# A change to a kernel

A Trainium2 kernel in Tile. Each change is traced through the code before it is run; then its result is given, and at the end why.

## The inputs

From the reference program:

~~~python
D_MODEL = 1024
BATCH = 1
SEQ = 1024
DEPTH = 2
GRID_W = 64
CTX_LEN = 256
N_EVEN = (DEPTH + 1) // 2
N_ODD = DEPTH // 2
D_FF = -(-8 * D_MODEL // (3 * 256)) * 256
RMS_EPS = 1e-6
FOURIER_CH = D_MODEL // 2
FOURIER_GROUPS = 4
FOURIER_GDIM = FOURIER_CH // FOURIER_GROUPS
HY_CH = D_MODEL - FOURIER_CH
HY_ORDER = 2
HY_SHORT = 3
HY_BANDS = 16
HY_EMB = 1 + 2 * HY_BANDS
HY_FILTER_HID = 64
HY_FAST_DECAY = 0.3
HY_SLOW_DECAY = 1.5
HY_DECAY_TARGET = 1e-2
AB_IN = FOURIER_CH + (HY_ORDER + 1) * HY_CH
NA_HEADS = 16
NA_HEAD_DIM = D_MODEL // NA_HEADS
NA_KH_MAX = 8
NA_KW = 16
NA_QCOLS = NA_KW
NA_KCOLS = 2 * NA_KW
kernel_name = "hybrid_fnet_hyena_natten_dit"
_drawn_inputs = setup_inputs
def setup_inputs(seed: int = 0) -> dict:
    key = jax.random.key(seed)
    ks = jax.random.split(key, 26)
    D = D_MODEL
    def nrm(k, shape, s):
        return jax.random.normal(k, shape, jnp.float32) * s
    return {
        "x": nrm(ks[0], (BATCH, SEQ, D), 1.0),
        "c": nrm(ks[1], (BATCH, D), 1.0),
        "ctx": nrm(ks[2], (BATCH, CTX_LEN, D), 1.0),
        "c_ctx": nrm(ks[3], (D,), 1.0),
        "ada_w": nrm(ks[4], (DEPTH, D, 6 * D), 0.5 * D ** -0.5),
        "ada_b": nrm(ks[5], (DEPTH, 6 * D), 0.02),
        "norm1_g": 1.0 + nrm(ks[6], (DEPTH, D), 0.02),
        "norm2_g": 1.0 + nrm(ks[7], (DEPTH, D), 0.02),
        "ffn_w_gate": nrm(ks[8], (DEPTH, D, D_FF), D ** -0.5),
        "ffn_w_up": nrm(ks[9], (DEPTH, D, D_FF), D ** -0.5),
        "ffn_w_down": nrm(ks[10], (DEPTH, D_FF, D), D_FF ** -0.5),
        "ab_w_in": nrm(ks[11], (N_EVEN, D, AB_IN), D ** -0.5),
        "ab_w_out": nrm(ks[12], (N_EVEN, FOURIER_CH + HY_CH, D), D ** -0.5),
        "hy_conv_w": nrm(ks[13], (N_EVEN, HY_SHORT, (HY_ORDER + 1) * HY_CH), HY_SHORT ** -0.5),
        "hy_conv_b": nrm(ks[14], (N_EVEN, (HY_ORDER + 1) * HY_CH), 0.02),
        "hy_f_w1": nrm(ks[15], (N_EVEN, HY_EMB, HY_FILTER_HID), HY_EMB ** -0.5),
        "hy_f_b1": nrm(ks[16], (N_EVEN, HY_FILTER_HID), 0.02),
        "hy_f_freq": 1.0 + nrm(ks[17], (N_EVEN, HY_FILTER_HID), 0.02),
        "hy_f_w2": nrm(ks[18], (N_EVEN, HY_FILTER_HID, HY_FILTER_HID), HY_FILTER_HID ** -0.5),
        "hy_f_b2": nrm(ks[19], (N_EVEN, HY_FILTER_HID), 0.02),
        "hy_f_w3": nrm(ks[20], (N_EVEN, HY_FILTER_HID, 2 * HY_ORDER * HY_CH), HY_FILTER_HID ** -0.5),
        "hy_bias": nrm(ks[21], (N_EVEN, HY_ORDER, HY_CH), 0.5),
        "na_w_qkv": nrm(ks[22], (N_ODD, D, 3 * D), D ** -0.5),
        "na_w_out": nrm(ks[23], (N_ODD, D, D), D ** -0.5),
        "na_rpb": nrm(ks[24], (N_ODD, NA_HEADS, 2 * NA_KH_MAX - 1, 2 * NA_KW - 1), 0.1),
        "final_g": 1.0 + nrm(ks[25], (D,), 0.02),
    }
def setup_inputs(seed=0):
    import zlib
    import numpy as np
    out = dict(_drawn_inputs(seed))
    spreads = {}
    factors = {'norm1_g': 8.0,
     'norm2_g': 6.653,
     'hy_conv_b': 8.0,
     'hy_f_w1': 3.333,
     'hy_f_b1': 8.0,
     'hy_f_freq': 8.0,
     'hy_f_w2': 2.947,
     'hy_f_b2': 8.0,
     'hy_f_w3': 3.165,
     'na_rpb': 8.0,
     'final_g': 2.813}
    for name, (base, spread) in spreads.items():
        noise = np.random.default_rng([zlib.crc32(name.encode()), seed]).standard_normal(out[name].shape)
        drawn = base * np.exp(spread * noise) if base else spread * noise
        out[name] = __import__('jax').numpy.asarray(drawn.astype(out[name].dtype))
    for name, factor in factors.items():
        out[name] = (out[name] * factor).astype(out[name].dtype)
    return out
~~~

## The kernel

This version passes the check below. Parts that the changes do not touch are left out, as marked.

~~~python
import math
from contextlib import ExitStack
import numpy as np
import concourse.bass as bass
import concourse.tile as tile
from concourse import mybir
from concourse.masks import make_identity
F32 = mybir.dt.float32
F32R = mybir.dt.float32r
F16 = mybir.dt.float16
AF = mybir.ActivationFunctionType
ALU = mybir.AluOpType
AX = mybir.AxisListType.X
MUL, ADD, SUB, MAX, MIN = ALU.mult, ALU.add, ALU.subtract, ALU.max, ALU.min
P = 128
D = 1024
KB = D // P
LAT = 1024
CTX = 256
NFB = 22
HC = 512
NEG = -1.0e30
# ... lines 23 to 39 left out
def _lin(a, b, n):
    f = np.float32
    st = (np.arange(n, dtype=f) * f(1.0 / (n - 1))).astype(f)
# ... lines 43 to 51 left out
    nb = H // P
# ... lines 53 to 60 left out
    lo = math.log(1e-2) / 1.5
    hi = math.log(1e-2) / 0.3
# ... lines 63 to 90 left out
        for j, part in enumerate(_parts16(m)):
# ... lines 92 to 97 left out
    nb = H // P
# ... lines 99 to 103 left out
def make_consts():
# ... lines 105 to 114 left out
    _, c, s, _ = fourier_consts(LAT)
    fc = np.zeros((2, 4, 2, P, 512), np.float32)
    for i, m in enumerate((c, s)):
        for j, part in enumerate(_hilo(m)):
            fc[i, :, j] = part.reshape(4, P, 512)
    out["fc_l"] = fc
    _, c, s, _ = fourier_consts(CTX)
    fc = np.zeros((3, 2, P, 256), np.float32)
    for j in range(2):
        ch, sh = _hilo(c)[j], _hilo(s)[j]
# ... lines 125 to 131 left out
        h, lo = _hilo(g)
# ... lines 133 to 149 left out
    def ap(self, part, b, pc):
        if pc > 2:
            return self.t[(part, b, 1)][:, (pc - 3) * 256:(pc - 2) * 256]
        return self.t[(part, b, pc)]
class Builder:
    def __init__(self, ctx, tc, a, out, taps=None, stop=None):
# ... lines 156 to 159 left out
        self.p4 = ent(tc.tile_pool(name="p4", bufs=20))
        self.p2 = ent(tc.tile_pool(name="p2", bufs=35))
        self.pg = ent(tc.tile_pool(name="pg", bufs=4))
        self.pt = ent(tc.tile_pool(name="pt", bufs=6))
        self.pko = ent(tc.tile_pool(name="pk", bufs=4))
        self.pw = ent(tc.tile_pool(name="pw", bufs=2))
        self.pp = ent(tc.tile_pool(name="pp", bufs=6, space=bass.MemoryType.PSUM))
# ... lines 167 to 169 left out
        self.banks = 8
        self.sq = {}
    def nm(self, s):
        self.k += 1
        return f"{s}_{self.k}"
    def S4(self, dt=F32, w=1024):
        return self.p4.tile([P, w], dt, tag="s4", name=self.nm("s4"))
    def S2(self, dt=F32, w=512):
        return self.p2.tile([P, w], dt, tag="s2", name=self.nm("s2"))
    def G(self, dt=F32, w=512):
        return self.pg.tile([P, w], dt, tag="g", name=self.nm("g"))
    def T(self, dt=F32, w=512):
        self.tk = (getattr(self, "tk", 0) + 1) % 8
        if self.tk >= 6 and self.banks == 8 and not hasattr(self, "od"):
            return self.TK(dt, w)
        return self.pt.tile([P, w], dt, tag="t", name=self.nm("t"))
    def TK(self, dt=F32, w=512):
        return self.pko.tile([P, w], dt, tag="tk", name=self.nm("tk"))
    def PS(self):
        self.pk = (self.pk + 1) % self.banks
        return self.PQ() if self.pk >= 6 else self.pp.tile([P, 512], F32, tag="ps", name=self.nm("ps"))
    def PQ(self):
        return self.pq.tile([P, 512], F32, tag="pq", name=self.nm("pq"))
    def C(self, w, dt=F32, p=P):
        return self.cp.tile([p, w], dt, name=self.nm("c"), tag=self.nm("ct"))
    def DR(self, shape):
# ... lines 196 to 201 stand in the diff
        if self.taps is not None and name in self.taps:
            if ap.dtype != F32:
                ap = ap.bitcast(F32)
            self.nc.sync.dma_start(self.taps[name], ap)
    def mm(self, o, l, r, st, sp):
        self.nc.tensor.matmul(o, l, r, start=st, stop=sp)
    def split(self, src, hi, lo, pool=False):
        nc = self.nc
# ... lines 210 to 217 stand in the diff
            hi = self.pw.tile([P, 1024], F32R, tag="wh", name=self.nm("wh"))
            lo = self.pw.tile([P, 1024], F32R, tag="wl", name=self.nm("wl"))
        self.ld(st.rearrange("p (n k) -> p n k", n=4) if cut else st[:, :w], src)
        self.split(st[:, :w], hi[:, :w], lo[:, :w])
        return hi, lo
    def mat(self, w, dt=F32R):
        self.mk ^= 1
        return self.pw.tile([P, w], dt, tag=("wh", "wl")[self.mk], name=self.nm("mat"))
    def cmat(self, w, src, view=None, small=False):
        if small:
            st, m = self.S2(F16), self.S2(F32R, w)
            self.ld(view(st[:, :w]) if view else st[:, :w], src)
            self.nc.scalar.copy(m, st[:, :w])
            return m
        st = self.pw.tile([P, w], F16, tag="ws", name=self.nm("cs"))
        self.ld(view(st) if view else st, src)
        m = self.mat(w)
        self.nc.scalar.copy(m, st)
        return m
    def lin(self, wh, wl, off, ks, x, pcs, view=lambda x: x):
        acc = {pc: self.PS() for pc in pcs}
        n = len(ks)
        for i, kb in enumerate(ks):
            sl = slice(off + i * P, off + (i + 1) * P)
            for w, part in ((wh, 0), (wh, 1), (wl, 0)):
                for pc in pcs:
                    self.mm(acc[pc][:, :WID[pc]], w[:, sl], view(x.ap(part, kb, pc)),
                            i == 0 and w is wh and part == 0, i == n - 1 and w is wl)
        return acc
    def new_act(self, pcs=PCS, wide=True, blocks=range(KB)):
        act = Act()
        for pc in (0, 1):
            for b in blocks if pc in pcs else ():
                if wide:
                    t = self.S4(F32R)
# ... lines 253 to 267 left out
        self.ident = self.C(P)
        make_identity(nc, self.ident)
        self.ones = self.C(P)
        nc.vector.memset(self.ones, 1.0)
        self.eps = self.C(1)
# ... lines 273 to 282 left out
    def load_cond(self, conds=(0, 1), wide=True):
        self.cond = []
        for nme in [("c", "c_ctx")[i] for i in conds]:
            t = self.S4() if wide else None
            t = [t[:, :512], t[:, 512:]] if wide else [self.S2(), self.S2()]
            for j, x in enumerate(t):
                self.ld(x, self.a[nme][:, j * 512:(j + 1) * 512].partition_broadcast(P))
                self.nc.scalar.activation(x, x, AF.Silu)
            self.cond.append(t)
    def ada_group(self, l, m, conds, where):
        nc, a = self.nc, self.a
        for nb in range(m * 8, m * 8 + 8):
            if where == "s2":
                st = [self.S2(), self.S2()]
                for j in (0, 1):
                    self.ld(st[j], a["ada_w"][l, nb, :, j * 512:(j + 1) * 512])
            else:
                t = self.mat(1024, F32) if where == "mat" else self.pw.tile([P, 1024], F32, tag="ws",
                                                                            name=self.nm("aw"))
                self.ld(t, a["ada_w"][l, nb])
                st = [t[:, :512], t[:, 512:]]
            for c in reversed(conds):
                half = self.pt.tile([P, 2], F32, tag="ah", name=self.nm("ah"))
                for j in (0, 1):
                    o = st[j] if c == 0 else self.T()
                    nc.vector.tensor_tensor_reduce(o, st[j], self.cond[c][j], 1.0, 0.0, MUL, ADD,
                                                   half[:, j:j + 1])
                nc.vector.tensor_tensor(self.ada[(l, c)][:, nb:nb + 1], half[:, 0:1], half[:, 1:2], ADD)
            yield
        sl = slice(m * 8, m * 8 + 8)
        for c in conds:
            t = self.ada[(l, c)]
            nc.vector.tensor_tensor(t[:, sl], t[:, sl], self.adab[:, l * 48 + m * 8:l * 48 + m * 8 + 8], ADD)
            if m in (1, 4):
                g = (0 if m == 1 else 2) + l
                nc.vector.scalar_tensor_tensor(t[:, sl], t[:, sl], 1.0, self.gs[:, g * 8:g * 8 + 8], op0=ADD, op1=MUL)
    def ada_col(self, l, pc, m, b):
        return self.ada[(l, 1 if pc == 2 else 0)][:, m * 8 + b:m * 8 + b + 1]
    def square(self, x, b, pc):
        nc = self.nc
        w = WID[pc]
        t = self.TK()
# ... lines 325 to 330 left out
    def squares_pool(self, x, w):
        nc = self.nc
        for b in range(KB):
            nc.scalar.activation(x[b], x[b], AF.Square)
            if b % 4:
                nc.gpsimd.tensor_tensor(x[b & 4], x[b & 4], x[b], ADD)
        return [x[0][:, :w], x[4][:, :w]]
    def rms(self, pc):
# ... lines 339 to 361 stand in the diff
        w = WID[pc]
        sh, sc = self.ada_col(l, pc, m, b), self.ada_col(l, pc, m + 1, b)
        t = self.T()
        nc.vector.scalar_tensor_tensor(t[:, :w], x[b], sc, r[:, :w], op0=MUL, op1=MUL)
        hi, lo = act.ap(0, b, pc), act.ap(1, b, pc)
        nc.scalar.activation(hi, t[:, :w], AF.Identity, bias=sh)
        nc.vector.scalar_tensor_tensor(lo, t[:, :w], sh, hi.bitcast(F32), op0=ADD, op1=SUB)
    def norm(self, h, pcs, l, m, act):
        rs = [self.rms(pc) for pc in pcs]
        for pc, r in zip(pcs, rs):
            for b in range(KB):
                self.norm_block({b: h.ap(0, b, pc)}, b, pc, l, m, act, r)
    def filter_mlp(self):
        nc, a = self.nc, self.a
        z = self.S4(F32, 640)[:66]
        self.ld(z, a["zf"])
        w1 = self.T(F32, P)[:66]
        self.ld(w1, a["w1f"])
        w2 = self.T(F32, P)
# ... lines 381 to 385 left out
        for layer, w in enumerate((w1, w2)):
            s = self.S4(F32, 640)
            for c0, cw in ((0, 512), (512, 128)):
                ps = self.PS()
# ... lines 390 to 392 left out
            n = self.S4(F32, 640)
            nc.vector.tensor_scalar(n, s, 1.0 / (2.0 * math.pi), 12582912.0, op0=MUL, op1=ADD)
            nc.vector.tensor_scalar(n, n, 12582912.0, None, op0=SUB)
            for cst in (6.28125, 0.0019350051879882812, 3.019916050561733e-07):
                nc.vector.scalar_tensor_tensor(s, n, -cst, s, op0=MUL, op1=ADD)
            self.clamp = nc.vector.tensor_scalar(s, s, 3.1415925, -3.1415925, op0=MIN, op1=MAX).ins
# ... lines 399 to 417 left out
    def filter_raw(self, sq, raws):
        nc, a = self.nc, self.a
        nb = 4 if sq == "l" else 1
        w3, st = {}, []
# ... lines 422 to 458 left out
    def filter_spectrum(self, sq, o, raw):
        nc, a = self.nc, self.a
        nb = 4 if sq == "l" else 1
        acc = self.S2()
# ... lines 463 to 492 left out
        for i in (0, 1, 2, 3):
            cls, eo = i % 2, i // 2
            accs = [self.PS() for _ in range(nb)]
# ... lines 496 to 540 left out
        ps = self.PS()
# ... lines 542 to 555 left out
        for pc in (0, 1, 2):
# ... lines 557 to 573 left out
        for nb in order:
# ... lines 575 to 602 left out
    def hy_forward(self, sq, o):
        nc, a = self.nc, self.a
        PS, T = (self.PS, self.T) if sq == "l" else (self.PQ, self.T)
        nb = 4 if sq == "l" else 1
# ... lines 607 to 620 left out
        for cls in (0, 1):
            for fb in range(nb):
# ... lines 623 to 643 left out
                for kind, (x0, x1, op) in enumerate((((c, fr), (s, g), SUB), ((c, g), (s, fr2), ADD))):
# ... lines 645 to 648 left out
                    if nb == 4:
                        key = (kind, cls, fb // 2)
# ... lines 651 to 658 left out
    def hy_inverse(self, sq, o, y):
        nc, a = self.nc, self.a
        PS, T = (self.PS, self.T) if sq == "l" else (self.PQ, self.T)
        nb = 4 if sq == "l" else 1
# ... lines 663 to 667 left out
        for h in range(H // hw):
# ... lines 669 to 675 left out
            def product(part, fi, i, fb, cb):
                kind, cls = (0, i) if i < 2 else (1, i - 2)
                cs = slice(cb * P, (cb + 1) * P)
                for f in range(fb, min(fb + 2, nb)):
                    m = ms[(i, fb)][:, (f % 2) * 512:(f % 2) * 512 + 512]
                    if nb == 4:
                        yh, yl = (q[:, (f % 2) * 512:(f % 2) * 512 + 512][:, cs] for q in Y[(kind, cls, f // 2)])
                        first, last = fi == 0 and f == 0, fi == 1 and f == nb - 1
                        sl = slice(part * 256, part * 256 + 256)
                    else:
                        yh, yl = (q[:, cs] for q in Y[(kind, cls, 0)])
                        first, last = fi == 0 and part == 0, fi == 1 and part == 1
# ... lines 688 to 703 left out
            for cb in range(4):
# ... lines 705 to 714 left out
                k1, r1 = kap[:, cb:cb + 1], rn[:, cb:cb + 1]
# ... lines 716 to 738 left out
    def fourier(self, sq, y):
        nc, a = self.nc, self.a
        PS, T = (self.PS, self.T) if sq == "l" else (self.PQ, self.T)
        nb = 4 if sq == "l" else 1
# ... lines 743 to 766 left out
        for g in range(4):
# ... lines 768 to 846 left out
            raw = self.S4() if sq == "l" else self.S2()
# ... lines 848 to 860 left out
        ps = PS()
        self.mm(ps[:, 0:4], cgf, q, True, True)
        nc.vector.tensor_copy(mid, ps[:, 0:4])
        for g in range(4):
            nc.vector.tensor_copy(raws[g][:, H:H + 1], mid[:, g:g + 1])
            for pc in ((0, 1) if sq == "l" else (2,)):
                src = raws[g][:, 512 * pc:512 * pc + 512] if sq == "l" else raws[g][:, :256]
                self.split(src, y.ap(0, g, pc), y.ap(1, g, pc))
    def out_proj(self, wname, y, groups, h, l, m, after):
        nc, a = self.nc, self.a
        todo = [nb for pcs in groups for nb in range(KB)]
        ready = []
        def fetch():
            if todo:
                ready.append(self.weights(a[wname][todo.pop(0)]))
        fetch()
        for pcs in groups:
            for nb in range(KB):
                wh, wl = ready.pop(0)
                fetch()
                acc = self.lin(wh, wl, 0, range(KB), y, pcs)
                for pc in pcs:
                    w = WID[pc]
                    t = h.ap(0, nb, pc)
                    nc.vector.scalar_tensor_tensor(t, acc[pc][:, :w], self.ada_col(l, pc, m, nb), t, op0=MUL, op1=ADD)
                    self.square(t, nb, pc)
            after(pcs)
    def pair(self, key, wide):
        if wide:
            t = self.S4(F32R)
            t = (t[:, :512], t[:, 512:])
        else:
            t = (self.S2(F32R), self.S2(F32R))
        self.X[key] = t
        return t
    def wino_first(self, h, l, m, r):
        nc = self.nc
        self.X, self.raw = {}, {}
        for j in range(4):
            for b in (j, j + 4):
# ... lines 901 to 938 stand in the diff
            st.append(self.pw.tile([P, 1024], F32, tag="ws", name=self.nm("ws")))
            self.ld(st[-1], x)
        wh = self.pw.tile([P, 1024], F32R, tag="wh", name=self.nm("wh"))
        wl = self.pw.tile([P, 1024], F32R, tag="wl", name=self.nm("wl"))
# ... lines 943 to 950 stand in the diff
        nc.vector.tensor_tensor(s1, a21, a22, ADD)
        nc.vector.tensor_tensor(s2, s1, a11, SUB)
        op("S2", s2)
        op("S1", s1)
        s3, s4 = self.T(), self.T()
        nc.vector.tensor_tensor(s3, a11, a21, SUB)
        op("S3", s3)
# ... lines 958 to 964 stand in the diff
            for j in range(4):
                (wh, wl), (xh, xl) = w[a], self.X[(b, j)]
                sl = slice(j * P, (j + 1) * P)
                for x, y in ((wh, xh), (wh, xl), (wl, xh)):
                    nc.tensor.matmul(ps, x[:, sl], y, start=first and j == 0 and x is wh and y is xh,
                                     stop=j == 3 and x is wl, skip_group_check=True)
        def snap(ps):
            t = tile()
            nc.scalar.copy(t, ps)
            return t
        pa = self.PS()
        prod(pa, "A11", "B11", True)
        c11 = snap(pa)
        yield
        pc = self.PS()
        prod(pc, "A12", "B21", True)
        nc.vector.tensor_tensor(c11, pc, c11, ADD)
        yield
        prod(pa, "S2", "T2", False)
        c12 = snap(pa)
        yield
        pb = self.PS()
        prod(pb, "S1", "T1", True)
        yield
        prod(pa, "S3", "T3", False)
        c22 = snap(pa)
        nc.vector.tensor_tensor(c22, pb, c22, ADD)
        yield
        prod(pa, "A22", "T4", False)
        yield
        prod(pb, "S4", "B22", False)
# ... lines 996 to 1019 stand in the diff
                x = up[(r, c)]
                nc.vector.tensor_tensor(g, x, g, MUL)
                self.ldr(hidd[2 * i + r][:, c * 512:(c + 1) * 512], g)
# ... lines 1023 to 1042 stand in the diff
            gate = dict(self.res)
            for k in ((0, 0), (1, 1), (0, 1)):
                nc.scalar.activation(gate[k], gate[k], AF.Silu)
            t = self.G()
            nc.scalar.activation(t, gate[(1, 0)], AF.Silu)
# ... lines 1048 to 1062 stand in the diff
                    if pc == 2:
                        t = self.S2(F32R)
                        hi, lo = t[:, :256], t[:, 256:]
                    elif fb < 20 if pc == 0 else fb >= (10 if l == 0 else 7):
                        t = self.S4(F32R)
# ... lines 1068 to 1074 stand in the diff
                    hid.put(1, fb, pc, lo)
            for nb in range(KB):
                acc = {pc: self.PS() for pc in pcs}
                for pc in pcs:
# ... lines 1079 to 1092 stand in the diff
                        sl = slice(i * P, (i + 1) * P)
                        for x, part in ((wh, 0), (wh, 1), (wl, 0)):
                            for pc in pcs:
                                self.mm(acc[pc][:, :WID[pc]], x[:, sl], hid.ap(part, kb, pc),
                                        kb == 0 and x is wh and part == 0, kb == NFB - 1 and x is wl)
                for pc in pcs:
                    w = WID[pc]
# ... lines 1100 to 1107 stand in the diff
        self.vd = self.DR([10 * P, D])
        mx = self.C(20)
        for tbs in ((0, 1, 2, 3), (4, 5, 6, 7, 8, 9)):
            for ch in range(2):
                acc = {tb: self.PS() for tb in tbs}
                for kp in range(4):
                    wh, wl = self.weights(a["wv"][ch, kp])
                    for tb in tbs:
                        pc, off = (2, (tb - 8) * P) if tb >= 8 else (tb // 4, (tb % 4) * P)
                        for j in (0, 1):
# ... lines 1118 to 1122 left out
                            self.mm(acc[tb], xl, h, False, kb == KB - 1)
                for tb in tbs:
                    t = self.T()
                    nc.scalar.copy(t, acc[tb])
# ... lines 1127 to 1134 left out
        nc.vector.reciprocal(m1, m2)
        nc.vector.tensor_scalar(self.vs, m1, 8192.0, None, op0=MUL)
        nc.vector.tensor_scalar(self.vsi, m2, 1.0 / 8192.0, None, op0=MUL)
    def attn_prep(self, pr, u):
        nc, a = self.nc, self.a
        kk = [self.S4(F32R), self.S4(F32R)]
        kc = self.S2(F32R)
        qs, vt = {}, []
        def lin(wh, wl, pc, acc, view=lambda x: x):
            acc[pc] = self.PQ()
# ... lines 1145 to 1151 left out
        def value(c):
            st = self.T()
            w = 512 if c < 4 else 256
            if c < 4:
                src = self.vd[0:LAT].rearrange("(g r w) c -> r w g c", g=4, r=4)
# ... lines 1157 to 1168 left out
        acc = {}
        wk = self.aw
        for pc in (0, 1, 2):
# ... lines 1172 to 1184 left out
        for pc in (0, 1):
# ... lines 1186 to 1202 left out
    def attn_load(self, pr):
        qs, kk, kc, vt = self.prep[pr]
        for hf in (0, 1):
            osb = {}
            for hd in (0, 1):
                for c0 in (0, 2):
                    yield self.attn_item(pr * 2 + hd, hd, hf, c0, qs[(hd, hf)], kk[hd], kc[:, hd * 256:hd * 256 + 256], vt,
                                         osb, pr if hd == 1 and c0 == 2 else None)
    def attention(self, u, fill):
        self.prep = {}
        self.od = [[self.DR([P, LAT]) for _ in range(2)] for _ in range(8)]
        self.banks = 6
# ... lines 1215 to 1219 left out
        for k in range(64 + ahead):
            it = next(load, None)
            if it is not None:
                items.append(it)
            for stage in range(3):
                i = k - ahead - stage
                if 0 <= i < 64:
                    next(items[i], None)
                while done < (k * 3 + stage + 5) * n / 24:
                    done += next(prep)
        for it in items[-2:]:
            for _ in it:
                pass
        self.banks = 8
        for _ in prep:
            pass
    def attn_item(self, head, hd, hf, c0, qs, kk, kc, vt, osb, out):
        nc, a = self.nc, self.a
        rlo = 4 * hf
        bias, loc = [], []
# ... lines 1240 to 1246 stand in the diff
            for part in (0, 1):
                self.mm(pctx[:, i * 256:i * 256 + 256], q[part], kc, part == 0, part == 1)
        for i in (0, 1):
            c = c0 + i
            q = [t[:, c * P:(c + 1) * P] for t in qs]
            ps = self.PS()
            for part in (0, 1):
                kv = kk.rearrange("p (r w) -> p r w", w=64)[:, rlo:rlo + 12, KSTART[c]:KSTART[c] + 32]
                self.mm(ps[:, :384], q[part], kv, part == 0, part == 1)
            loc.append(ps)
        yield
        st = self.pt.tile([P, 16], F32, tag="st", name=self.nm("st"))
        cm, mx, nm, s1, s2, rv = (st[:, 2 * i:2 * i + 2] for i in range(6))
        nc.vector.tensor_reduce(cm, pctx.rearrange("p (i k) -> p i k", i=2), axis=AX, op=MAX)
        for i in (0, 1):
            nc.vector.tensor_tensor_reduce(bias[i], loc[i][:, :384], bias[i], 1.0, cm[:, i:i + 1], ADD, MAX,
                                           mx[:, i:i + 1])
        nc.vector.tensor_scalar(nm, mx, -1.0, None, op0=MUL)
        pc = self.T()
        for i in (0, 1):
            nc.scalar.activation(bias[i], bias[i], AF.Exp, bias=nm[:, i:i + 1], accum_out=s1[:, i:i + 1])
            nc.scalar.activation(pc[:, i * 256:i * 256 + 256], pctx[:, i * 256:i * 256 + 256], AF.Exp,
                                 bias=nm[:, i:i + 1], accum_out=s2[:, i:i + 1])
        nc.vector.tensor_tensor(s1, s1, s2, ADD)
        nc.vector.reciprocal(rv, s1)
        pts = []
        for src, n in ((pc, 4), (bias[0], 3), (bias[1], 3)):
            ps = self.PS()
            for j in range(n):
                nc.tensor.transpose(ps[:, j * P:(j + 1) * P], src[:, j * P:(j + 1) * P], self.ident)
            t = self.S2(F16, 1024)
            w = n * P
            nc.scalar.copy(t[:, :w], ps[:, :w])
            nc.vector.tensor_tensor(t[:, 512:512 + w], ps[:, :w], t[:, :w], SUB)
            pts.append(t)
        yield
        o = self.PS()
# ... lines 1284 to 1312 left out
        ps = self.PS()
# ... lines 1314 to 1317 left out
        nc.vector.scalar_tensor_tensor(ol, ps, self.vsi, oh.bitcast(F32), op0=MUL, op1=SUB)
# ... lines 1319 to 1329 left out
        tiles = []
# ... lines 1331 to 1335 left out
    def run(self):
# ... lines 1337 to 1348 left out
        xs, rs = {}, {}
# ... lines 1350 to 1389 left out
        for i, _ in enumerate(fr):
# ... lines 1391 to 1398 left out
        for i, _ in enumerate(sp):
# ... lines 1400 to 1415 left out
        for _ in filt:
            pass
        self.banks = 6
# ... lines 1419 to 1429 left out
        def every(g, n):
            for i, _ in enumerate(g):
                if i % n == n - 1:
                    next(cc, None)
# ... lines 1434 to 1436 left out
        y.t.update(self.new_act(pcs=(0, 1), wide=False, blocks=range(4, 8)).t)
        fl = self.fourier("l", y)
        for i, _ in enumerate(self.hy_inverse("l", 1, y)):
            if i % 2: next(cc, None)
            if i in (4, 12):
                next(fl)
        drain(cc)
        self.banks = 8
        drain(fl)
        self.banks = 6
# ... lines 1447 to 1451 left out
        def load_h(pcs):
            for pc in pcs:
                for b, t in enumerate(self.load_x(pc)):
                    h.put(0, b, pc, t)
        uf = Act()
        hs0 = [self.DR([P, 1280]) for _ in range(KB)]
        hs1 = [self.DR([P, 1280]) for _ in range(KB)]
        def spill(h, hs, pcs):
            for pc in pcs:
                for b in range(KB):
                    self.ldr(hs[b][:, pc * 512:pc * 512 + WID[pc]], h.ap(0, b, pc))
        rest = []
        def after1(pcs):
            spill(h, hs0, pcs)
            if 0 in pcs:
                uf.t.update(self.new_act(pcs=(2,)).t)
                rs = [self.rms(pc) for pc in pcs]
# ... lines 1469 to 1475 stand in the diff
        self.out_proj("w_out", y, [(2, 0), (1,)], h, 0, 2, after1)
        for b in range(8):
            self.tap(f"h1_{b}", h.ap(0, b, 0))
        u1 = Act()
# ... lines 1480 to 1492 stand in the diff
        self.values(u1)
        h2, o, h4 = Act(), Act(), Act()
        def load_o(b, pcs):
            for part in (0, 1):
                if 0 in pcs:
                    t = self.S4(F32R)
# ... lines 1499 to 1511 stand in the diff
        def first_part(pc):
            for nb in range(KB):
                wh, wl = self.weights(a["w_out2"][nb, :, :768], 768)
                acc = self.PQ()
                for kb in range(6):
                    if pc == 0 and nb == 0:
                        load_o(kb, (0,))
                        yield 1
                    if pc == 0 and nb == 2:
                        load_o(kb, (1,))
                    if kb == 2:
                        load_h2(nb, pc)
                    for w, part in ((wh, 0), (wh, 1), (wl, 0)):
                        self.mm(acc, w[:, kb * P:(kb + 1) * P], by_row(o.ap(part, kb, pc)),
                                kb == 0 and w is wh and part == 0, kb == 5 and w is wl)
                    yield 0.5
                add_h(nb, pc, acc)
        self.attention(u1, first_part(0))
        for b in (6, 7):
            load_o(b, (0, 1))
        def last_part(pc):
            for i in (0, 1):
                wh, wl = self.weights(a["w_out2"][4 * i:4 * i + 4, :, 768:].rearrange("n p k -> p n k"), 1024, True)
                for j in range(4):
                    acc = self.lin(wh, wl, j * 256, (6, 7), o, (pc,), by_row)
                    add_h(4 * i + j, pc, acc[pc])
# ... lines 1538 to 1546 stand in the diff
            w = WID[pc]
            n = 1024 // w
            for b0 in range(0, KB, n):
                t = self.S4()
                for j in range(n):
                    b = b0 + j
                    nc.vector.scalar_tensor_tensor(t[:, j * w:(j + 1) * w], h4.ap(0, b, pc), self.gs[:, 32 + b:33 + b],
                                                   r[:, :w], op0=MUL, op1=MUL)
                self.ld(self.out[b0:b0 + n, :, OFF[pc]:OFF[pc] + w].rearrange("b p t -> p b t"),
                        t.rearrange("p (b t) -> p b t", b=n))
# ... lines 1557 to 1563 stand in the diff
    o["x_t"] = f["x"][0].T.reshape(KB, P, LAT)
    o["ctx_t"] = f["ctx"][0].T.reshape(4, 2, P, CTX).transpose(0, 2, 1, 3).reshape(4, P, 512)
    o["c"] = f["c"].reshape(1, D)
    o["c_ctx"] = f["c_ctx"].reshape(1, D)
    o["ada_w"] = f["ada_w"].transpose(0, 2, 1).reshape(2, 48, P, D)
    o["ada_b"] = f["ada_b"].reshape(96, P).T
    gs = np.concatenate([f["norm1_g"].reshape(16, P), f["norm2_g"].reshape(16, P), f["final_g"].reshape(8, P)])
    o["gs"] = gs.T
# ... lines 1572 to 1577 left out
    o["gate"] = np.stack([wblk(f["ffn_w_gate"][l]) for l in range(2)])
    o["up"] = np.stack([wblk(f["ffn_w_up"][l]) for l in range(2)])
    o["down"] = np.stack([w.reshape(NFB, P, KB, P).transpose(1, 2, 0, 3).reshape(P, KB, NFB * P)
                          for w in f["ffn_w_down"]])
    qkv = f["na_w_qkv"][0]
    o["wq"] = wblk(qkv[:, :D])
    o["wk"] = wblk(qkv[:, D:2 * D])
    o["wv"] = qkv[:, 2 * D:].reshape(4, 2, P, 2, 512).transpose(3, 0, 2, 1, 4).reshape(2, 4, P, 1024)
# ... lines 1586 to 1595 left out
    o["skip"] = f["hy_bias"][0].reshape(8, P).T
    rpb = f["na_rpb"][0]
    bias = np.full((16, 2, 4, P, 384), NEG, np.float32)
    for hf in range(2):
        for r in range(8):
            row = 8 * hf + r
            rs = min(max(row - 4, 0), 8)
            for c in range(4):
                for w in range(16):
                    qc = 16 * c + w
                    ws = min(max(qc - 8, 0), 48)
# ... lines 1607 to 1629 left out
~~~

## The check

Each version is built for the chip and then run in the instruction-level simulator with its race detector on. The run must end, and the outputs must be finite and agree with the reference within bounds. A version can fail by a data race, a semaphore race, a deadlock, NaN or inf, wrong values, a read of memory that it has not written, or a refusal by the build. The simulator fills memory that was never written with NaN and refuses most reads of bytes that still belong to an earlier tile. Tile gives a tile its slot at its first write; tiles of one tag take their slots in the order in which the code first writes them, while other ready work may be reordered; a deadlock over slots is found when the kernel is built.

## Change 1, to the kernel above

~~~diff
--- before.py
+++ after.py
@@ -196,6 +196,8 @@
         return self.dr.tile(shape, F32, name=self.nm("d"), tag=self.nm("dt"))
     def ld(self, out, in_):
         self.nc.sync.dma_start(out, in_)
+    def lda(self, out, in_):
+        self.nc.scalar.dma_start(out, in_)
     def ldr(self, out, in_):
         self.nc.gpsimd.dma_start(out, in_)
     def tap(self, name, ap):
@@ -210,8 +212,8 @@
         self.last_hi = nc.scalar.copy(hi, src).ins
         eng = nc.gpsimd if pool else nc.vector
         eng.tensor_tensor(lo, src, hi.bitcast(F32), SUB)
-    def weights(self, src, w=1024, cut=False, keep=None):
-        st = self.pw.tile([P, 1024], F32, tag="ws", name=self.nm("ws"))
+    def weights(self, src, w=1024, cut=False, keep=None, wide=False):
+        st = self.S4() if wide else self.pw.tile([P, 1024], F32, tag="ws", name=self.nm("ws"))
         if keep:
             hi, lo = keep
         else:
@@ -339,23 +341,11 @@
         return self.rms_rest(self.sq.pop(pc), WID[pc], self.T())
     def rms_rest(self, accs, w, out):
         nc = self.nc
-        n = w // P
-        bank = self.PS if self.banks == 8 else self.PQ
-        ps = bank()
-        for j in range(n):
-            for i, acc in enumerate(accs):
-                self.mm(ps[:, 2 * j:2 * j + 1], acc[:, j * P:(j + 1) * P], self.ones[:, 0:1], i == 0,
-                        i == len(accs) - 1)
-        r = self.pt.tile([P, 4], F32, tag="rs", name=self.nm("rs"))
-        nc.scalar.activation(r[:, :n], ps[:, :2 * n].rearrange("p (j t) -> p j t", t=2)[:, :, 0], AF.Sqrt,
-                             scale=1.0 / D, bias=self.eps)
-        self.recip = nc.vector.reciprocal(r[:, :n], r[:, :n]).ins
-        dg = self.T()
-        for j in range(n):
-            nc.scalar.mul(dg[:, j * P:(j + 1) * P], self.ident, r[:, j:j + 1])
-        ps = bank()
-        self.mm(ps[:, :w], self.ones, dg[:, :w], True, True)
-        nc.scalar.copy(out[:, :w], ps[:, :w])
+        ps = self.PS() if self.banks == 8 else self.PQ()
+        for i, acc in enumerate(accs):
+            self.mm(ps[:, :w], self.ones, acc, i == 0, i == len(accs) - 1)
+        nc.scalar.activation(out[:, :w], ps[:, :w], AF.Sqrt, scale=1.0 / D, bias=self.eps)
+        self.recip = nc.vector.reciprocal(out[:, :w], out[:, :w]).ins
         return out
     def norm_block(self, x, b, pc, l, m, act, r):
         nc = self.nc
@@ -901,38 +891,48 @@
                 t = self.S2()
                 sh, sc = self.ada_col(l, 0, m, b), self.ada_col(l, 0, m + 1, b)
                 nc.vector.scalar_tensor_tensor(t, h.ap(0, b, 0), sc, r, op0=MUL, op1=MUL)
-                hi, lo = self.pair(("B11" if b < 4 else "B21", j), False)
+                hi, lo = self.pair(("B11" if b < 4 else "B21", j), l == 0)
                 nc.scalar.activation(hi, t, AF.Identity, bias=sh)
                 nc.vector.scalar_tensor_tensor(lo, t, sh, hi.bitcast(F32), op0=ADD, op1=SUB)
                 self.raw[b] = t
+                yield
     def wino_second(self, h, l, m, r):
         nc = self.nc
         dsh = self.C(4)
         ad = self.ada[(l, 0)]
         nc.vector.tensor_tensor(dsh, ad[:, m * 8 + 4:m * 8 + 8], ad[:, m * 8:m * 8 + 4], SUB)
+        def out(key, j, src):
+            hi, lo = self.pair((key, j), l == 1 or len(self.X) < 17)
+            nc.scalar.copy(hi, src)
+            nc.vector.tensor_tensor(lo, src, hi.bitcast(F32), SUB)
+        ts = []
         for j in range(4):
-            t12, t22 = self.T(), self.T()
+            sh = self.ada_col(l, 1, m, j + 4)
+            t12, t22 = self.S2(), self.S2()
             for b, t in ((j, t12), (j + 4, t22)):
                 nc.vector.scalar_tensor_tensor(t, h.ap(0, b, 1), self.ada_col(l, 1, m + 1, b), r, op0=MUL, op1=MUL)
-            sh = self.ada_col(l, 1, m, j + 4)
             t11, t21 = self.raw.pop(j), self.raw.pop(j + 4)
-            def out(key, src):
-                hi, lo = self.pair((key, j), True)
-                nc.scalar.copy(hi, src)
-                nc.vector.tensor_tensor(lo, src, hi.bitcast(F32), SUB)
             nc.vector.tensor_tensor(t11, t12, t11, SUB)
             t2 = self.T()
             nc.vector.scalar_tensor_tensor(t2, t22, sh, t11, op0=ADD, op1=SUB)
-            out("T2", t2)
-            out("T1", t11)
+            out("T2", j, t2)
+            nc.vector.scalar_tensor_tensor(t21, t21, sh, t2, op0=ADD, op1=SUB)
+            ts.append((t11, t12, t22, t21))
+            yield
+        for j in range(4):
+            out("T1", j, ts[j][0])
+            yield
+        for j in range(4):
+            t11, t12, t22, t21 = ts[j]
+            sh = self.ada_col(l, 1, m, j + 4)
             nc.vector.scalar_tensor_tensor(t12, t22, dsh[:, j:j + 1], t12, op0=ADD, op1=SUB)
-            out("T3", t12)
-            nc.vector.scalar_tensor_tensor(t21, t21, sh, t2, op0=ADD, op1=SUB)
-            out("T4", t21)
-            hi, lo = self.pair(("B22", j), True)
+            out("T3", j, t12)
+            out("T4", j, t21)
+            hi, lo = self.pair(("B22", j), l == 1 or len(self.X) < 17)
             nc.scalar.activation(hi, t22, AF.Identity, bias=sh)
             nc.vector.scalar_tensor_tensor(lo, t22, sh, hi.bitcast(F32), op0=ADD, op1=SUB)
-    def wino_weights(self, src):
+            yield
+    def wino_weights(self, src, early=False):
         nc = self.nc
         st = []
         for x in src:
@@ -943,8 +943,9 @@
         self.split(st[0], wh, wl)
         a11, a12, a21, a22 = (t[:, c:c + 512] for t in st for c in (0, 512))
         w = {"A11": (wh[:, :512], wl[:, :512]), "A12": (wh[:, 512:], wl[:, 512:])}
+        yield w
         def op(key, x):
-            hi, lo = self.T(F32R) if key == "S4" else self.S2(F32R), self.S2(F32R)
+            hi, lo = self.T(F32R) if key == "S4" else self.S2(F32R), self.T(F32R) if key == "S2" and early else self.S2(F32R)
             self.split(x, hi, lo)
             w[key] = (hi, lo)
         s1, s2 = self.T(), self.T()
@@ -958,7 +959,7 @@
         op("A22", a22)
         nc.vector.tensor_tensor(s4, a12, s2, SUB)
         op("S4", s4)
-        return w
+        yield w
     def wino_steps(self, w, tile):
         nc = self.nc
         def prod(ps, a, b, first):
@@ -996,24 +997,24 @@
         nc.vector.tensor_tensor(c12, pb, c12, ADD)
         self.res = {(0, 0): c11, (0, 1): c12, (1, 1): c22, (1, 0): pa}
         yield
-    def ffn(self, l, u, h, hs, groups, second, after):
+    def ffn(self, l, u, h, hs, groups, second, after, keep=None):
         nc, a = self.nc, self.a
         hidd = [self.DR([P, 1280]) for _ in range(NFB)]
         todo = iter(())
         if u is not None:
-            self.load_cond()
-            todo = (x for m in (0, 1) for x in self.ada_group(1, m, (0, 1), "ws"))
             for fb in range(NFB):
-                gh, gl = self.weights(a["gate"][l, fb])
-                uh, ul = self.weights(a["up"][l, fb])
+                gh, gl = self.weights(a["gate"][l, fb], wide=True)
+                uh, ul = self.weights(a["up"][l, fb], wide=True)
                 ga = self.lin(gh, gl, 0, range(KB), u, (2,))[2]
                 ua = self.lin(uh, ul, 0, range(KB), u, (2,))[2]
                 t = self.T()
                 nc.scalar.activation(t[:, :256], ga[:, :256], AF.Silu)
                 nc.vector.tensor_tensor(t[:, :256], ua[:, :256], t[:, :256], MUL)
                 self.ldr(hidd[fb][:, 1024:], t[:, :256])
-                next(todo, None)
-        second()
+                if fb >= 2:
+                    next(second, None)
+            self.load_cond()
+            todo = (x for m in range(6) for x in self.ada_group(1, m, (0, 1) if m < 2 else (0,), "ws"))
         def finish(i, gate):
             up = self.res
             for (r, c), g in gate.items():
@@ -1023,20 +1024,31 @@
         def take(g, n):
             for _ in range(n):
                 next(g, None)
+        def pair_of(i):
+            return [self.wino_weights([a[n][l, 2 * i], a[n][l, 2 * i + 1]]) for n in ("gate", "up")]
         prev = None
         for i in range(NFB // 2 + 1):
             g = None
             if i < NFB // 2:
-                wg = self.wino_weights([a["gate"][l, 2 * i], a["gate"][l, 2 * i + 1]])
-                g = self.wino_steps(wg, self.G)
+                wg, wu = pair_of(i)
+                w = next(wg)
+                if i == 0:
+                    next(wu)
+                    for k, _ in enumerate(second):
+                        if k == 4:
+                            next(wg)
+                if i or l == 0:
+                    next(wg)
+                g = self.wino_steps(w, self.G)
                 take(g, 1)
             if prev is not None:
                 take(prev[0], 2)
                 finish(i - 1, prev[1])
             if g is None:
                 break
-            wu = self.wino_weights([a["up"][l, 2 * i], a["up"][l, 2 * i + 1]])
-            up = self.wino_steps(wu, self.TK)
+            if i:
+                next(wu)
+            up = self.wino_steps(next(wu), self.TK)
             take(g, 4)
             take(up, 1)
             take(g, 2)
@@ -1048,15 +1060,12 @@
             gate[(1, 0)] = t
             take(up, 4)
             prev = (up, gate)
-        self.down(l, hidd, hs, h, groups, after)
-    def down(self, l, hidd, hs, h, groups, after):
+            take(todo, 5)
+        self.down(l, hidd, hs, h, groups, after, keep)
+    def down(self, l, hidd, hs, h, groups, after, keep):
         nc, a = self.nc, self.a
         for pcs in groups:
             hid = Act()
-            todo = iter(())
-            if l == 0 and 0 in pcs:
-                self.load_cond((0,), False)
-                todo = (x for m in range(2, 6) for x in self.ada_group(1, m, (0,), "ws"))
             for fb in range(NFB):
                 for pc in pcs:
                     w = WID[pc]
@@ -1068,7 +1077,7 @@
                         hi, lo = t[:, :512], t[:, 512:]
                     else:
                         hi, lo = self.S2(F32R), self.S2(F32R)
-                    self.ld(lo.bitcast(F32), hidd[fb][:, pc * 512:pc * 512 + w])
+                    self.ldr(lo.bitcast(F32), hidd[fb][:, pc * 512:pc * 512 + w])
                     nc.scalar.copy(hi, lo.bitcast(F32))
                     nc.vector.tensor_tensor(lo, lo.bitcast(F32), hi.bitcast(F32), SUB)
                     hid.put(0, fb, pc, hi)
@@ -1079,14 +1088,13 @@
                     if pc < 2 or nb % 2 == 0:
                         t = self.S2()
                         if pc < 2:
-                            self.ld(t, hs[nb][:, pc * 512:pc * 512 + 512])
+                            self.ldr(t, hs[nb][:, pc * 512:pc * 512 + 512])
                             h.put(0, nb, pc, t)
                         else:
                             for k in (0, 1):
-                                self.ld(t[:, k * 256:k * 256 + 256], hs[nb + k][:, 1024:])
+                                self.ldr(t[:, k * 256:k * 256 + 256], hs[nb + k][:, 1024:])
                                 h.put(0, nb + k, 2, t[:, k * 256:k * 256 + 256])
                 for ks in KCH:
-                    next(todo, None)
                     w = len(ks) * P
                     wh, wl = self.weights(a["down"][l, :, nb, ks[0] * P:ks[0] * P + w], w)
                     for i, kb in enumerate(ks):
@@ -1100,8 +1108,8 @@
                     t = h.ap(0, nb, pc)
                     nc.vector.scalar_tensor_tensor(t, acc[pc][:, :w], self.ada_col(l, pc, 5, nb), t, op0=MUL, op1=ADD)
                     self.square(t, nb, pc)
-            for _ in todo:
-                pass
+                    if l == 0 and pc < 2:
+                        self.lda(keep[nb][:, pc * 512:pc * 512 + 512], t)
             after(pcs)
     def values(self, u):
         nc, a = self.nc, self.a
@@ -1240,7 +1248,7 @@
         pctx = self.PS()
         for i in (0, 1):
             c = c0 + i
-            b = self.S2(F32, 384)
+            b = self.G(F32, 384)
             self.ld(b, a["bias"][head, hf, c])
             bias.append(b)
             q = [t[:, c * P:(c + 1) * P] for t in qs]
@@ -1469,7 +1477,8 @@
                 for b in range(KB):
                     self.norm_block({b: h.ap(0, b, 2)}, b, 2, 0, 3, uf, rs[0])
                 load_h((1,))
-                self.wino_first(h, 0, 3, rs[1])
+                for _ in self.wino_first(h, 0, 3, rs[1]):
+                    pass
             else:
                 rest.append(self.rms(1))
         load_h((2, 0))
@@ -1480,13 +1489,9 @@
         hd = [self.DR([P, LAT]) for _ in range(KB)]
         def after2(pcs):
             u1.t.update(self.new_act(pcs=pcs).t)
-            for pc in pcs:
-                for b in range(KB):
-                    if pc < 2:
-                        self.ld(hd[b][:, pc * 512:pc * 512 + 512], h3.ap(0, b, pc))
             self.norm(h3, pcs, 1, 0, u1)
         h3 = Act()
-        self.ffn(0, uf, h3, hs0, [(0,), (1,), (2,)], lambda: self.wino_second(h, 0, 3, rest.pop()), after2)
+        self.ffn(0, uf, h3, hs0, [(0,), (1,), (2,)], (x for r in rest for x in self.wino_second(h, 0, 3, r)), after2, hd)
         for b in range(8):
             self.tap(f"h2_{b}", h.ap(0, b, 0))
         pass
@@ -1499,13 +1504,13 @@
                     o.put(part, b, 0, t[:, :512])
                     o.put(part, b, 1, t[:, 512:])
                 for pc in pcs:
-                    self.ld(o.ap(part, b, pc).bitcast(F32), self.od[b][part][:, pc * 512:pc * 512 + 512])
+                    self.ldr(o.ap(part, b, pc).bitcast(F32), self.od[b][part][:, pc * 512:pc * 512 + 512])
         def add_h(nb, pc, acc):
             t = h2.ap(0, nb, pc)
             nc.vector.scalar_tensor_tensor(t, acc, self.ada_col(1, pc, 2, nb), t, op0=MUL, op1=ADD)
         def load_h2(nb, pc):
             t = self.S2()
-            self.ld(t, hd[nb][:, pc * 512:pc * 512 + 512])
+            self.ldr(t, hd[nb][:, pc * 512:pc * 512 + 512])
             h2.put(0, nb, pc, t)
         def by_row(x):
             return x.rearrange("p (h r c) -> p r h c", r=8, h=4)
@@ -1538,9 +1543,10 @@
                     self.square(h2.ap(0, 4 * i + j, pc), 4 * i + j, pc)
         last_part(0)
         spill(h2, hs1, (0,))
-        self.wino_first(h2, 1, 3, self.rms(0))
-        for _ in first_part(1):
-            pass
+        first = self.wino_first(h2, 1, 3, self.rms(0))
+        for i, _ in enumerate(first_part(1)):
+            if i % 3 == 1:
+                next(first, None)
         last_part(1)
         spill(h2, hs1, (1,))
         def scale_out(pc, r):
@@ -1557,7 +1563,7 @@
         def after4(pcs):
             scale_out(pcs[0], self.rms(pcs[0]))
         r1 = self.rms(1)
-        self.ffn(1, None, h4, hs1, [(0,), (1,)], lambda: self.wino_second(h2, 1, 3, r1), after4)
+        self.ffn(1, None, h4, hs1, [(0,), (1,)], self.wino_second(h2, 1, 3, r1), after4)
 def host_layout(i):
     f = {k: np.asarray(v) for k, v in i.items()}
     o = {}
~~~

### Trace

1. Hunks in order.
- `lda`: a DMA helper on the scalar queue.
- `weights(wide=)`: staging from tag `s4` (20 slots) instead of `ws`.
- `rms_rest`: one matmul of `self.ones` over the whole `acc` into one bank, Sqrt and reciprocal on `out`; tag `rs`, `dg` and one bank dropped.
- `wino_first` and `wino_second`: generators; pair widths move between `s4` and `s2`; `t12`, `t22` move from `T` to `s2` (35 slots).
- `wino_weights`: generator with two yields; `early` flag.
- `ffn`: wide staging, `second` interleaved, `load_cond` and `todo` moved, new order of weights.
- `down`: loads via `ldr`, `todo` gone, `lda` to `keep`.
- Attention bias: tag `g` (4 slots).
- Callers: drained or interleaved generators, `hd` passed as `keep`, `ldr` loads.

2. `rms_rest`. Old: column sums per 128 tokens, then a diagonal and a broadcast. New: `self.mm(ps[:, :w], self.ones, acc, ...)`. All-ones 128x128 stationary gives, in each partition, the column sum over partitions, so `out[:, t]` is the same norm in every partition. At w=512 this is one full 2 KiB bank, which is legal. `start` is only on the first `acc`, `stop` on the last. Sqrt goes PSUM to SBUF with `bias=self.eps`, and the reciprocal is in place on fp32. For pc 2, w is 256: is `acc` 256 wide? `squares_pool` returns `x[0][:, :w]`, so it is. The list made by `square` sits in left-out lines 325 to 330, so its width for pc 2 is not visible. This stays open.

3. Generator plumbing for layer 0. `(x for r in rest for x in self.wino_second(h, 0, 3, r))`: `rest` was filled in `after1((1,))` during `out_proj`, before `ffn` is called. `wino_second` yields 4+4+4=12 times. `next(second, None)` runs at fb 2..21, 20 times, so all pairs are written before the Winograd loop. `wino_first` for layer 0 is drained on the spot, so `self.raw` has its 8 tiles.

4. Arithmetic of `wino_second`. Phase 1: t11 = t12 - raw_j; t2 = t22 + sh - t11; T2 written; t21 = raw + sh - t2. Phase 2 writes T1 from t11. Phase 3: t12 = t22 + dsh - t12, T3; T4 from t21; B22 from t22 + sh. These are the same expressions as before, and `t2` is read before it dies. Values agree.

5. Slots of `s4` in layer 0. `wino_first` takes 8 wide pairs. `len(self.X) < 17` holds for lengths 8 to 16: four T2, four T1, T3 of j=0, so 9 more, 17 in all. Staging `gh`, `uh` needs 2, so 19 of 20. Does `uf` also sit in `s4`? It would make at least 21 if it used four. `u1` pcs 0 and 1 already take 16 in attention, and `attn_prep` takes two `S4` in `kk` while `u1` is still read, so four more for pc 2 could not fit in the passing code; context activations are therefore in `s2`. After the context loop `load_cond` takes 2: 19. It fits.

6. Slots of `s2` in the context loop. h pc 1: 8, raw: 8, uf: 8, total 24. Phase 1 adds two and frees two h tiles per j: peak 26. T1 frees 4: 20. Phase 3: j=0 adds T4 and B22 (24), frees three (21); j=1 adds 6 (27), then 24; j=2 30, then 27; j=3 33, then 30. Peak 33 of 35. When uf dies, 22 stay. One `wino_weights` needs 9: 31. The second operand's writes then wait for gate tiles, which are released by gate products that write no `s2` and no `t`. No cycle.

7. Order of `wg` and `wu` at i=0. `next(wu)` asks for two `ws` while `wg` still needs its own two (`a11`, `a12`, `a21`, `a22`). With 2 slots, the loads of `wu` wait for the tail of `wg`. The tail writes tags `t` and `s2`; the head of `wu` writes `ws`, `wh`, `wl`. Does any tag put the tail behind the head? None is shared, so the tail can run first.

8. Layer 1, i=0. `s2`: narrow first pairs 16, raw 8, h2 pc 1 8 = 32; phase 1 peaks at 34. At k=4 the tail of `wg` wants 9; 3 are free, T1 frees 4 in total, phase 3 frees 12, and phase 3 for l=1 writes only `s4` (20 wide pairs, exactly 20 slots; the `o` tiles are dead by `last_part(1)`). The later T1 and T3 steps do not wait on `wg`, so it resolves. `if i or l == 0: next(wg)` correctly skips the step already taken; `next(wu)` at i=0 was the first yield and `next(wu)` in `wino_steps` the second. For i=5, one extra `next(wu)` restores the count.

9. `todo`: 6 groups of 8 yields = 48, with trailing bias code on the 49th call. `take(todo, 5)` runs for i=0..10, 55 calls, so it is exhausted. m 0 and 1 take both conditions, the rest only 0, and `self.cond` holds both. Does tag `tk` close a cycle? Worst case: three `up` results hold 3 of its 4 slots. `finish` frees them; it needs only the last two `prev` steps, which allocate no `tk`, no `ws` and no bank. It drains.

10. PSUM banks. `PS` walks 6 in turn in layer 0's ffn and 8 in layer 1's. Each Winograd call uses 3; counting from 0, `up`'s `pa` is call 3 of an iteration and is read by `finish` right after call 6, before call 9 in layer 0, or call 11 in layer 1.

11. `wino_first` for layer 1: `first_part(1)` yields 48 times, `i % 3 == 1` gives 16 calls, more than the 8 yields. `self.rms(0)` is evaluated at creation. h2 pc 0 and pc 1 have separate keys. `s2` ends at 32.

12. `hd` is now written by `self.lda(keep[nb]...)` right after the residual update of `t`, for pc 0 and 1 of layer 0; layer 1 never indexes `keep`. `load_h2` reads all 8 blocks of both, later. Tile tracks DRAM tiles and the read gets its semaphore. `ldr` loads keep `bitcast(F32)` on both sides; the Trainium skill says a float32r destination would count as a cast, and here there is none.

13. Attention bias in `g`: two per item; item n's first stage is traced before item n-1's second, so 4 live, exactly 4. Item n+1 waits on stage 2 of item n-1, traced earlier. 384 columns fit. No other printed user in attention.

14. Weighing. No printed line leads to a failure. Riskiest are the tight slot counts, `s2` peak 33 or 34 of 35 and `s4` 20 of 20, closed by `len(self.X) < 17` and by the phase order. The unseen width of `square`'s accumulator for pc 2 is the remaining doubt. The version is forecast to pass.

Verdict before the run: it passes the check (chance of passing: 75 in 100).

### Result

The version passed the check. It also gave the right result on a Trainium2 chip.

## Why change 1 passed

A near version deadlocked:

~~~text
DeadlockException: Deadlock detected!
Tile ws_2396_10217 (needed by I-10218, InstDMACopy from kernel.py::198) is waiting for a slot of tag 'ws' of pool 'pw' (bufs=2); all of that tag's slots are held by ws_2376_10166, ws_2377_10168.
Tile s4_2174_8702 (needed by I-8705, InstDMACopy from kernel.py::198) is waiting for a slot of tag 's4' of pool 'p4' (bufs=20); all of that tag's slots are held by s4_2018_8242, s4_2020_8247, s4_2022_8252, s4_2024_8257, s4_2026_8262, s4_2028_8267, s4_2030_8272, s4_2032_8277, s4_2137_8605, s4_2138_8610, s4_2139_8613, s4_2143_8623, s4_2144_8628, s4_2145_8631, s4_2149_8641, s4_2150_8646, s4_2151_8649, s4_2155_8659, s4_2156_8664, s4_2157_8667.
[cut]
~~~

From that version to this one (the hunks that bear on the fault; 12 others are left out):

~~~diff
--- before.py
+++ after.py
@@ -900,7 +903,8 @@
         nc.vector.tensor_tensor(dsh, ad[:, m * 8 + 4:m * 8 + 8], ad[:, m * 8:m * 8 + 4], SUB)
         def out(key, j, src):
-            hi, lo = self.pair((key, j), l == 1 or len(self.X) < 20)
+            hi, lo = self.pair((key, j), l == 1 or len(self.X) < 17)
             nc.scalar.copy(hi, src)
             nc.vector.tensor_tensor(lo, src, hi.bitcast(F32), SUB)
+        ts = []
         for j in range(4):
             sh = self.ada_col(l, 1, m, j + 4)
@@ -908,21 +912,26 @@
             for b, t in ((j, t12), (j + 4, t22)):
                 nc.vector.scalar_tensor_tensor(t, h.ap(0, b, 1), self.ada_col(l, 1, m + 1, b), r, op0=MUL, op1=MUL)
-            t11 = self.raw[j]
+            t11, t21 = self.raw.pop(j), self.raw.pop(j + 4)
             nc.vector.tensor_tensor(t11, t12, t11, SUB)
             t2 = self.T()
             nc.vector.scalar_tensor_tensor(t2, t22, sh, t11, op0=ADD, op1=SUB)
             out("T2", j, t2)
+            nc.vector.scalar_tensor_tensor(t21, t21, sh, t2, op0=ADD, op1=SUB)
+            ts.append((t11, t12, t22, t21))
+            yield
+        for j in range(4):
+            out("T1", j, ts[j][0])
+            yield
+        for j in range(4):
+            t11, t12, t22, t21 = ts[j]
+            sh = self.ada_col(l, 1, m, j + 4)
             nc.vector.scalar_tensor_tensor(t12, t22, dsh[:, j:j + 1], t12, op0=ADD, op1=SUB)
-            nc.vector.scalar_tensor_tensor(self.raw[j + 4], self.raw[j + 4], sh, t2, op0=ADD, op1=SUB)
-            hi, lo = self.pair(("B22", j), l == 1 or len(self.X) < 20)
+            out("T3", j, t12)
+            out("T4", j, t21)
+            hi, lo = self.pair(("B22", j), l == 1 or len(self.X) < 17)
             nc.scalar.activation(hi, t22, AF.Identity, bias=sh)
             nc.vector.scalar_tensor_tensor(lo, t22, sh, hi.bitcast(F32), op0=ADD, op1=SUB)
-            out("T1", j, t11)
-            self.raw[j] = t12
-        for j in range(4):
-            out("T3", j, self.raw[j])
-        for j in range(4):
-            out("T4", j, self.raw[j + 4])
-    def wino_weights(self, src):
+            yield
+    def wino_weights(self, src, early=False):
         nc = self.nc
         st = []
@@ -988,9 +998,8 @@
         self.res = {(0, 0): c11, (0, 1): c12, (1, 1): c22, (1, 0): pa}
         yield
-    def ffn(self, l, u, h, hs, groups, second, after):
+    def ffn(self, l, u, h, hs, groups, second, after, keep=None):
         nc, a = self.nc, self.a
         hidd = [self.DR([P, 1280]) for _ in range(NFB)]
         todo = iter(())
-        second()
         if u is not None:
             for fb in range(NFB):
@@ -1003,5 +1012,7 @@
                 nc.vector.tensor_tensor(t[:, :256], ua[:, :256], t[:, :256], MUL)
                 self.ldr(hidd[fb][:, 1024:], t[:, :256])
-            self.load_cond(wide=False)
+                if fb >= 2:
+                    next(second, None)
+            self.load_cond()
             todo = (x for m in range(6) for x in self.ada_group(1, m, (0, 1) if m < 2 else (0,), "ws"))
         def finish(i, gate):
~~~

The riskiest place is tag `s4`, with 20 slots, during layer 0's context loop. The Winograd pairs written by `wino_first` and `wino_second` stay live until the Winograd loop after it, while `weights(..., wide=True)` also stages through `self.S4()`.

In the passing version `wino_first` takes 8 wide pairs. The test `len(self.X) < 17` admits 9 more (lengths 8 to 16), so 17 are held. `gh` and `uh` staging bring this to 19, and later `load_cond()` also adds only 2. The other 11 pairs go to `s2`.

The near version tested `len(self.X) < 20` and called `second()` before the context loop. Its message lists 8 holders, `s4_2018` to `s4_2032`, and 12 more in threes (T2, B22, T1): 20 of 20. Counting names, T3 and T4 take 16 after `s4_2157`, so `s4_2174` is the first wide gate staging. It waits for pairs whose readers, the Winograd products, come after it and need `wh` and `wl` tiles that follow those of the context loop in their tags.

The `ws_2396` wait is the first up load behind the first gate's two staging tiles, likely a consequence. The rule comes from the message and the code: a tile cannot be placed when all slots of its tag are held by tiles whose readers themselves wait behind it. Whether 20 with interleaving would pass was not run.

The trace in hindsight. The forecast was right. Step 5 decided it: 17 wide pairs plus 2 staging tiles, 19 of 20, which is the count the near version overran. Step 14 names `len(self.X) < 17` as the closing line, which matches.

No step that decides the result is false, but two details are off. Step 8 says "For i=5" where the line `if i:` covers every i above 0. Step 12 says that the `ldr` loads have `bitcast(F32)` on both sides; only the float32r destinations carry it, and the DRAM sources are F32 tiles already, so there is still no cast.

Step 2 rested on left-out lines for the width of the accumulator for pc 2, and the pass settles that doubt. The lines that allocate `uf` are left out; step 5 inferred from the slot counts in attention that it sits in `s2`, and step 6 built on that. The near version's message agrees in that all 20 holders of `s4` are Winograd pairs. Step 9 reached its `tk` conclusion without seeing every writer of that tag.

To carry over. When staging moves into a tag that also holds long-lived operands, count the operands live across the staging loop plus the staging tiles against `bufs`, and check that the cap on those operands leaves the staging tiles free slots.
